# A change to a kernel

A Trainium2 kernel in Tile. Each change is traced through the code before it is run; then its result is given, and at the end why.

## The inputs

From the reference program:

~~~python
D_MODEL = 1024
BATCH = 1
SEQ = 256
DEPTH = 2
N_MIXERS = 2
N_A_LAYERS = (DEPTH + 1) // 2
N_B_LAYERS = DEPTH // 2
HGRN_EXPAND = 128
HGRN_HEADS = D_MODEL // HGRN_EXPAND
HGRN_FDIM = HGRN_HEADS * HGRN_EXPAND
HGRN_IDIM = D_MODEL // HGRN_HEADS
HGRN_CHUNK = 64
ATTN_HEADS = 8
ATTN_HEAD_DIM = D_MODEL // ATTN_HEADS
MOBA_BLOCK = 256
MOBA_TOPK = 3
MOBA_QCHUNK = 32
REL_BUCKETS = 32
REL_MAX_DISTANCE = 1024
D_FF = -(-(8 * D_MODEL) // (3 * 256)) * 256
RMS_EPS = 1e-6
kernel_name = "hgrn2_moba_interleaved_hybrid"
_drawn_inputs = setup_inputs
def setup_inputs(seed: int = 0) -> dict:
    key = jax.random.key(seed)
    ks = jax.random.split(key, 14)
    nrm = lambda k, shape, fan_in: jax.random.normal(k, shape, jnp.float32) * (fan_in ** -0.5)
    gain = lambda k, shape: 1.0 + 0.02 * jax.random.normal(k, shape, jnp.float32)
    return {
        "x": jax.random.normal(ks[0], (BATCH, SEQ, D_MODEL), jnp.float32),
        "norm_mix": gain(ks[1], (DEPTH, D_MODEL)),
        "norm_ffn": gain(ks[2], (DEPTH, D_MODEL)),
        "hgrn_w_in": nrm(ks[3], (N_A_LAYERS, D_MODEL, 2 * HGRN_FDIM + 2 * D_MODEL), D_MODEL),
        "hgrn_lb_logits": 1.0 + 0.1 * jax.random.normal(ks[4], (N_A_LAYERS + 1, HGRN_FDIM), jnp.float32),
        "hgrn_out_norm": gain(ks[5], (N_A_LAYERS, D_MODEL)),
        "hgrn_w_out": nrm(ks[6], (N_A_LAYERS, D_MODEL, D_MODEL), D_MODEL),
        "moba_w_in": nrm(ks[7], (N_B_LAYERS, D_MODEL, 3 * D_MODEL), D_MODEL),
        "moba_w_out": nrm(ks[8], (N_B_LAYERS, D_MODEL, D_MODEL), D_MODEL),
        "rel_bias_table": 0.5 * jax.random.normal(ks[9], (REL_BUCKETS, ATTN_HEADS), jnp.float32),
        "ffn_w13": nrm(ks[10], (DEPTH, D_MODEL, 2 * D_FF), D_MODEL),
        "ffn_w2": nrm(ks[11], (DEPTH, D_FF, D_MODEL), D_FF),
        "final_norm": gain(ks[12], (D_MODEL,)),
    }
def setup_inputs(seed=0):
    import zlib
    import numpy as np
    out = dict(_drawn_inputs(seed))
    spreads = {}
    factors = {'norm_mix': 3.82,
     'norm_ffn': 2.915,
     'hgrn_lb_logits': 6.041,
     'hgrn_out_norm': 4.554,
     'final_norm': 2.883}
    for name, (base, spread) in spreads.items():
        noise = np.random.default_rng([zlib.crc32(name.encode()), seed]).standard_normal(out[name].shape)
        drawn = base * np.exp(spread * noise) if base else spread * noise
        out[name] = __import__('jax').numpy.asarray(drawn.astype(out[name].dtype))
    for name, factor in factors.items():
        out[name] = (out[name] * factor).astype(out[name].dtype)
    return out
~~~

## The kernel

This version passes the check below. Parts that the changes do not touch are left out, as marked.

~~~python
from contextlib import ExitStack
import concourse.bass as bass
import concourse.tile as tile
from concourse import mybir
from concourse._compat import with_exitstack
from concourse.masks import make_identity
FT = mybir.dt.float32
FR = mybir.dt.float32r
I32 = mybir.dt.int32
U8 = mybir.dt.uint8
AF = mybir.ActivationFunctionType
OP = mybir.AluOpType
P = 128
S = 256
D = 1024
DFF = 2816
NH = 8
KT = D // P
FTN = DFF // P
EPS = 1e-6
SCALE = float(P) ** -0.5
MASKED = -1.0e30
MAGIC = 0x5F3759DF
CHUNK = 1024
# ... lines 25 to 31 stand in the diff
def quad(layer, k):
    return [("ffn_w2", layer, k + a, 512 * b, 512) for a, b in ((0, 1), (1, 0), (1, 1), (0, 0))]
def weight_plan():
    plan = []
    def token_major(name, c0):
# ... lines 37 to 42 left out
    def column(name, layer, c0, ks=range(KT)):
        for k in ks:
            plan.append((name, layer, k, c0, P))
# ... lines 46 to 55 left out
    def ffn(layer):
# ... lines 57 to 63 left out
        for j in range(4, FTN):
            column("ffn_w13", layer, P * j)
            column("ffn_w13", layer, DFF + P * j)
            if (j % 2 and 4 < j < FTN - 1) or j == FTN - 2:
                plan.extend(quad(layer, j - 5 + j // (FTN - 2)))
        last = [(k, nh) for k in range(FTN - 4, FTN) for nh in range(2)]
        for k, nh in last if layer else sorted(last, key=lambda p: p[::-1]):
            plan.append(("ffn_w2", layer, k, 512 * nh, 512))
    token_major("hgrn_w_in", 2 * D)
# ... lines 73 to 79 stand in the diff
    for h in range(NH):
        column("moba_w_in", 0, P * h)
        column("moba_w_in", 0, D + P * h)
    all_rows("moba_w_out")
    ffn(1)
# ... lines 85 to 88 left out
class Buf:
    def __init__(self, ring):
        self.ring, self.tile, self.readers, self.writers, self.held = ring, None, [], [], False
    def __getitem__(self, i):
        return self.tile[i]
class Ring:
    def __init__(self, make, bufs):
        self.make, self.bufs, self.past = make, bufs, []
    def new(self, held=False):
# ... lines 98 to 103 stand in the diff
    def new(self, held=False):
        b = Buf(self)
        b.held = held
        return b
    def first(self, order):
        best = None
        for s in self.slots:
            t = None if not s[2] else 0.0 if s[1] is None else order.done(s[1])
            if t is not None and (best is None or t < best[0]):
                best = t, s
        return best
# ... lines 115 to 119 left out
class Order:
# ... lines 121 to 123 left out
    def __init__(self):
        self.clock = {"V": 0.0, "A": 0.0, "G": 0.0, "S": 0.0}
        self.now = 0.0
        self.tile = 0.0
        self.dma = 0.0
        self.wait = {"V": [], "A": [], "G": [], "S": [], "T": []}
        self.seq = 0
    def op(self, eng, cost, fn, reads=(), writes=(), alloc=(), due=0.0, nbytes=0, early=None):
        o = Op()
        o.early = self.EARLY if early is None else early
        o.after, o.lag = None, 0.0
        o.eng, o.cost, o.fn, o.alloc, o.nbytes = eng, cost, fn, tuple(alloc), nbytes
        o.due, o.end, o.seq = self.tile + due, None, self.seq
        self.seq += 1
        deps = []
        for b in reads:
            deps += b.writers
        for b in writes:
            deps += b.readers
        o.deps = [d for d in dict.fromkeys(deps)]
        for b in reads:
            b.readers.append(o)
        for b in tuple(writes) + o.alloc:
            b.writers.append(o)
        self.wait[eng].append(o)
        return o
# ... lines 150 to 222 left out
    def need(self, cond):
        for _ in range(20000):
# ... lines 225 to 235 left out
        raise RuntimeError([(o.eng, o.due, o.fn) for w in self.wait.values() for o in w][:20])
# ... lines 237 to 251 left out
    def flush(self):
        while any(self.wait.values()):
            self.pump()
            self.now += 25.0
def cv(n, fast=False):
    return ((n / 2 if fast else n) + 66) / 0.96
def ca(n, ptr=0):
    return n / 1.2 + 93 + 93 * ptr
def cg(n):
    return 150 + 2.1 * n
def ct(n):
    return 4 * max(n, P) / 2.4 + 3
MM = 109.2
@with_exitstack
def hybrid_trunk(ctx: ExitStack, tc: tile.TileContext, wts, xT, par, gfin, tab, onehot, masks, out):
    nc = tc.nc
    V, A, G, T = nc.vector, nc.scalar, nc.gpsimd, nc.tensor
    ctx.enter_context(tc.manual_schedule())
    sb = ctx.enter_context(tc.tile_pool(name="sb", bufs=1))
    ps = ctx.enter_context(tc.tile_pool(name="ps", bufs=4, space=bass.MemoryType.PSUM))
    dr = ctx.enter_context(tc.tile_pool(name="dr", bufs=1, space=bass.MemoryType.DRAM))
    od = Order()
    rings = {}
    def cut(b, off, *dims):
        t = b.tile if hasattr(b, "ring") else b
        return bass.AP(tensor=t.tensor, offset=t.offset + off, ap=[list(t.ap[0])] + [list(d) for d in dims])
    def ring(tag, shape, bufs, dt=FT):
        if tag not in rings:
            rings[tag] = Ring(lambda: sb.tile(shape, dt, name=tag, tag=tag, bufs=bufs), bufs)
        return rings[tag]
    def new(tag, shape, bufs=1, dt=FT, held=False):
        return ring(tag, shape, bufs, dt).new(held)
    def alias(tag, other, shape, dt=FT):
        o = rings[other]
        rings[tag] = Ring(lambda: sb.tile(shape, dt, name=tag, tag=other, bufs=o.bufs), o.bufs)
        rings[tag].past = o.past
    def lay_out():
        sb.tile([P, 96], FT, name="lead")
        for t in ("whi", "wlo"):
            ring(t, [P, SUB], NSUB, FR).make()
        sb.tile([P, 48], FT, name="gap")
# ... lines 293 to 301 stand in the diff
        return b
    for g in "AB":
        rings["ps" + g] = Ring(lambda g=g: ps.tile([P, 512], FT, name="ps" + g, tag=g, bufs=4), 4)
    def bank(g, held=False):
        return rings["ps" + g].new(held)
# ... lines 307 to 313 left out
    class Mark:
        def __init__(self, end):
            self.end = end
    def wrote(b):
        b.writers = [Mark(od.now)]
    plan = weight_plan()
    RAW, NSUB = 6, 6
    lay_out()
    rings["raw"] = Slots([sb.tile([P, SUB], FT, name=f"raw{i}") for i in range(RAW)])
# ... lines 323 to 334 left out
    subs, at, then = [], 0, []
# ... lines 336 to 339 left out
    for si, (_, n) in enumerate(segs):
# ... lines 341 to 357 left out
    def make_subs(upto):
        while ws["made"] < min(upto, len(subs)):
# ... lines 360 to 366 left out
            src = {"": raws, "D": diffs, "S": raws, "T": sums}[kind][si]
# ... lines 368 to 372 left out
                ws["A"] = od.op("V", cv(n, True), lambda h=h, r=src, n=n: V.tensor_copy(h[:, :n], r[:, :n]), reads=[src], alloc=[h],
                      due=due - 10)
# ... lines 375 to 377 left out
            ov = od.op("V", cv(n), lambda h=h, lo=lo, r=src, o=o, n=n: V.tensor_tensor(
                lo[:, :n], r[:, o:o + n], h[:, :n].bitcast(FT), op=OP.subtract), reads=[src, h], alloc=[lo], due=due + .01)
# ... lines 380 to 392 left out
    diffs, sums, splits = {}, {}, []
# ... lines 394 to 399 left out
        od.op("V", cv(512), lambda: V.tensor_tensor(d.tile, a[:, :512], a[:, 512:], op=OP.subtract), reads=[a], alloc=[d],
              due=due - 1)
# ... lines 402 to 404 left out
        od.op("V", cv(SUB), lambda: V.tensor_tensor(halves(t.tile), halves(a.tile), cut(b, 512, (-512, 2), (1, 512)),
                                                    op=OP.add), reads=[a, b], alloc=[t],
              due=due - 8 if quads[si] == FTN - 6 else due + 1)
        if quads[si] == FTN - 6:
            od.op("V", cv(SUB), lambda: V.tensor_tensor(b.tile, a.tile, b.tile, op=OP.add), reads=[a], writes=[b],
                  due=due - 7).deps.append(loads[si + 1])
            return
        c0 = segs[si][0]
        od.op("G", 1000, lambda: nc.gpsimd.dma_start(b.tile, wts[c0 // CHUNK], accum_op=OP.add), writes=[b],
              nbytes=2 * 524288, due=due + 1)
    class Piece:
        def __init__(self, i, c, n):
            self.i, self.c, self.n = i, c, n
# ... lines 418 to 447 left out
    def mm(o, a, b, start=False, stop=False):
        T.matmul(o, a, b, start=start, stop=stop, skip_group_check=True)
    class X:
        def __init__(self, tag, k, bufs=2):
            self.h = new(f"{tag}h{k}", [P, S], bufs, FR, held=True)
            self.l = new(f"{tag}l{k}", [P, S], bufs, FR, held=True)
# ... lines 454 to 461 left out
        def free(self):
            for b in (self.h, self.l):
                b.held = False
                b.readers.append(Mark(od.now))
    def mm_w(o, w, x, start=False, stop=False):
        mm(o, w.hi, x.hi, start=start)
# ... lines 468 to 470 left out
        mm(o, w.hi, x.lo, stop=stop)
        od.main(MM, 1)
        od.pump()
    def mm_x(o, x, w, tt, start=False, stop=False, cost=2 * MM, tiles=2.0):
# ... lines 475 to 488 left out
    ones = ones128[:, 0:1]
# ... lines 490 to 494 left out
    for _ in range(8):
# ... lines 496 to 498 left out
    od.now = 1000.0
    pv = fixed("pv", [P, 8, KT])
    class Issued:
        def __init__(self, si):
            self.si = si
# ... lines 504 to 507 left out
    od.op("S", 60, lambda: A.dma_start(pv.tile, par), writes=[pv], nbytes=32768, due=-100)
# ... lines 509 to 519 left out
    bt = new("bt", [P, NH * 3 * P])
    bt.tile = bt.ring.make()
    def inside(tag, c0, n, bufs, b=bt):
        turn = [0]
        def make():
            turn[0] += 1
            c = c0 + n * ((turn[0] - 1) % bufs)
# ... lines 527 to 537 stand in the diff
    oh = fixed("oh", [33, NOH])
    tb = fixed("tb", [33, NH])
    V.memset(tb[32:33, :], MASKED)
    for z in (od.op("S", 60, lambda: nc.sync.dma_start(oh.tile, onehot), writes=[oh], nbytes=60000, due=100),
              od.op("S", 60, lambda: nc.sync.dma_start(tb[:32, :], tab), writes=[tb], nbytes=4000, due=100)):
        z.deps.append(Issued(13))
# ... lines 544 to 546 left out
        od.op("A", ca(S, 1), lambda: A.activation(hi.tile, hT[:, k, :], AF.Copy, scale=gain(g)[:, k:k + 1]),
              reads=[h, pv], alloc=[hi], due=due)
        od.op("V", 396, lambda: V.scalar_tensor_tensor(lo.tile, hT[:, k, :], gain(g)[:, k:k + 1], hi.tile.bitcast(FT),
                                                       op0=OP.mult, op1=OP.subtract),
              reads=[h, pv, hi], alloc=[lo], due=due + .1)
    class Stats:
        def __init__(self):
            self.acc = None
        def add(self, fn, n, bs, due):
            if self.acc is None:
                self.acc = a = new("sqacc", [P, 512], 2)
                od.op("A", ca(n), lambda: A.activation(a[:, :n], fn(), AF.Square), reads=bs, alloc=[a], due=due)
            else:
                a = self.acc
                s = new("sq", [P, 512], 2)
# ... lines 562 to 591 stand in the diff
            c = bank(g)
            def spread():
                for tt in range(2):
                    T.transpose(c[:, tt * P:tt * P + P], y[:, tt:tt + 1].to_broadcast([P, P]), ident)
            od.op("T", 220, spread, reads=[y], alloc=[c], due=due, early=700.0)
            self.row = r = new("rrow", [P, S], 2)
            od.op("A", ca(S), lambda: A.activation(r.tile, c[:, :S], AF.Copy), reads=[c], alloc=[r], due=due - 40)
# ... lines 599 to 603 left out
            od.op("V", cv(512), lambda: V.tensor_tensor(t.tile, flat(), row.tile.unsqueeze(1).to_broadcast([P, 2, S]),
                                                        op=OP.mult), reads=[b, row], alloc=[t], due=due)
            od.op("V", cv(512), lambda: V.tensor_tensor(h2, t.tile, h2, op=OP.add), reads=[t], writes=hb[2 * i:2 * i + 2], due=due)
        else:
            od.op("V", cv(512), lambda: V.tensor_tensor(h2, flat(), h2, op=OP.add), reads=[b], writes=hb[2 * i:2 * i + 2], due=due)
# ... lines 609 to 624 left out
        for kk in ks:
# ... lines 626 to 653 left out
    def feature_major(name, layer, c0, x, g):
        b = main_bank(g)
        for k in range(KT):
            mm_w(b[:, :S], piece(name, layer, k, c0, P), x[k], start=(k == 0), stop=(k == KT - 1))
        wrote(b)
        b.held = False
        return b
    st0 = Stats()
    x0 = {k: X("x", k) for k in range(KT)}
    for k in range(KT):
        split_x(x0, k, 0, 8 * k - 5)
    for i in range(4):
# ... lines 666 to 672 stand in the diff
        od.op("V", 80, lambda i=i: V.tensor_tensor(le[:, i], gain(5 + i), lbm.tile, op=OP.subtract), reads=[lbm],
              writes=[le], due=50)
    od.op("A", 110, lambda: A.activation(le.tile, le.tile, AF.Exp), reads=[le], writes=[le], due=50)
    od.op("V", 80, lambda: V.tensor_tensor(lbm.tile, le[:, 0], le[:, 1], op=OP.add), reads=[le], writes=[lbm], due=60)
    od.op("V", 120, lambda: V.reciprocal(lbm.tile, lbm.tile), reads=[lbm], writes=[lbm], due=60)
    od.op("V", 80, lambda: V.tensor_tensor(lb.tile, le[:, 0], lbm.tile, op=OP.mult), reads=[le, lbm], writes=[lb], due=60)
    od.op("V", 80, lambda: V.tensor_scalar(oml.tile, lb.tile, -1.0, 1.0, op0=OP.mult, op1=OP.add), reads=[lb],
          writes=[oml], due=60)
    xs = {k: X("x", k) for k in range(KT)}
# ... lines 682 to 684 left out
        due = 72 + 1.5 * k
        od.op("V", 396, lambda: V.scalar_tensor_tensor(f.tile, hT[:, k, :], gain(0)[:, k:k + 1], st0.row.tile,
                                                       op0=OP.mult, op1=OP.mult), reads=[st0.row, hb[k]],
              alloc=[f], due=due)
        od.op("A", ca(S), lambda: A.activation(hi.tile, f.tile, AF.Copy), reads=[f], alloc=[hi], due=due)
        od.op("V", cv(S), lambda: V.tensor_tensor(lo.tile, f.tile, hi.tile.bitcast(FT), op=OP.subtract),
              reads=[f, hi], alloc=[lo], due=due)
    for k in range(KT):
        scaled_x(k)
    ii = new("ii", [P, 2, D])
    ii.tile = ii.ring.make()
    ii.ring.past.append(ii)
    def evac_i(nh, tt, b):
        od.op("A", ca(512, 1), lambda: A.activation(ii[:, tt, 512 * nh:512 * nh + 512], b[:, :], AF.Copy,
                                                    scale=st0.col[:, tt:tt + 1]),
# ... lines 700 to 705 left out
        od.op("G", 300, lambda t=t: G.memset(t.tile, 0.0), writes=[t], due=0)
    us = {}
    sto = Stats()
    def normed(h, b, due):
        if h:
            return b, lambda: b[:, :S]
        t = new("xsf", [P, S], 3)
# ... lines 713 to 724 stand in the diff
            b = bank("A", held=True)
            r = Ring(lambda: b.tile, 1)
            user = Buf(r)
            user.readers, user.writers = b.readers, b.writers
            r.past.append(user)
            scored[i] = b, r, user
            return b
        b, r, _ = scored[i]
# ... lines 733 to 748 stand in the diff
            b, src = normed(h, b, 6)
            sg = new("sgf", [P, S], 2)
# ... lines 751 to 757 stand in the diff
                  reads=[f], alloc=[k2], due=7)
            for m in (1, 2, 4, 8, 16, 32):
                a, t = self.tot[m], new(f"tot{2 * m}", [P, S // (2 * m)], 2)
                self.tot[2 * m] = t
                def prod(a=a, t=t):
                    v = a.tile.rearrange("p (b z) -> p b z", z=2)
                    G.tensor_tensor(t.tile, v[:, :, 0], v[:, :, 1], op=OP.mult)
                od.op("G", cg(S // (2 * m)), prod, reads=[a], alloc=[t], due=8)
        def query(self, b):
# ... lines 767 to 773 stand in the diff
            od.op("V", cv(S), lambda: V.tensor_tensor(plain(), par(src()), par(sg.tile), op=OP.mult),
                  reads=[b, sg], alloc=[mov], due=6)
            k1, ev = self.k1, self.even
            od.op("G", cg(P), lambda: G.tensor_tensor(
                ev[:, EVEN].rearrange("p (a t) -> p a t", a=2), cut(mov, P, (192, 2), (1, 64)),
# ... lines 779 to 900 stand in the diff
                  reads=[b3], writes=[pm], due=due)
            far = pm.writers[-1]
            def s0e():
                v = b0[:, :384].rearrange("p (a y x) -> p a y x", a=2, y=3)[:, :, 0:3:2]
                V.copy_predicated(pm[:, 0:3:2].rearrange("p a (x z) -> p a z x", z=2),
                                  mk[:, :2 * P].rearrange("p (a z x) -> p a z x", a=2, z=2), v)
            for n, fn in ((P, lambda: take(2, cut(b0, 64, (192, 2), (2, 32), (1, 2)))),
                          (P, lambda: take(4, cut(b, 0, (64, 2), (4, 16), (1, 4)))),
                          (P, lambda: take(8, cut(b, P, (64, 2), (8, 8), (1, 8)))), (S, s0e)):
                od.op("V", cv(n) + 170, fn, reads=[b0, b, mk], writes=[pm], due=due).deps.append(far)
            self.pm = pm
            if before:
                before.result()
# ... lines 914 to 965 stand in the diff
    banks = [main_bank("B") for _ in range(4)]
    for k in range(KT):
        out_rows("hgrn_w_out", 0, k, us, banks, KT, lambda i: residual(i, banks[i], x1, 2, st1, sto.row, 4 * i))
    st1.finish("B", 30)
    REP = 16
    scr = dr.tile([P, NOH], FT, name="scr")
# ... lines 972 to 977 left out
    od.op("A", ca(P), lambda: A.activation(heads(tbh.tile), many, AF.Copy), reads=[tb], alloc=[tbh], due=40)
    od.op("V", cv(P), lambda: V.tensor_tensor(heads(tbl.tile), many, heads(tbh.tile.bitcast(FT)), op=OP.subtract),
          reads=[tb, tbh], alloc=[tbl], due=40)
    od.op("A", ca(NOH), lambda: A.activation(ohr.tile, oh.tile, AF.Copy), reads=[oh], alloc=[ohr], due=40)
# ... lines 982 to 989 left out
    od.op("G", 1000, lambda: G.dma_start(scr, e.tile), reads=[e], writes=[scr_b], nbytes=4 * P * NOH, due=80)
# ... lines 991 to 997 left out
    at = [si for si, (c0, _) in enumerate(segs) if c0 >= c][0] + 26
    tables = [(r, 64, 1, rows(r, 1, 64)) for r in range(0, P, 64)]
    tables += [(r, REP, j, rows(off - r, NOH - 1, REP)) for r in range(0, P, REP) for j, off in ((0, 255), (2, 511))]
    for i, (r, n, j, src) in enumerate(tables):
# ... lines 1002 to 1032 left out
        for half in range(2):
# ... lines 1034 to 1042 left out
    class Strassen:
        def __init__(self, layer, x, stats, main, places, quadrants, turns, also=None):
# ... lines 1045 to 1049 left out
            od.op("V", 80, lambda: V.tensor_scalar(self.minus.tile, stats.col.tile, -1.0, None, op0=OP.mult),
                  reads=[stats.col], alloc=[self.minus], due=20)
# ... lines 1052 to 1086 left out
                od.op("A", ca(512), lambda b=b: A.activation(g.tile, b[:, :], AF.Copy), reads=[b], alloc=[g], due=0)
                b = g
            od.op("V", cv(S), lambda: V.tensor_tensor(s.tile, b[:, :S], row.tile, op=OP.mult),
                  reads=[b, row], alloc=[s], due=due)
            od.op("A", ca(S), lambda: A.activation(s.tile, s.tile, AF.Silu), reads=[s], writes=[s], due=due)
# ... lines 1092 to 1096 left out
                od.op("V", cv(S), lambda: V.tensor_tensor(u[:, c], b[:, S:], s.tile, op=OP.mult), reads=[b, s], due=due,
                      **(dict(writes=[u]) if j % 2 else dict(alloc=[u])))
# ... lines 1099 to 1163 left out
        def early(self, p):
# ... lines 1165 to 1208 left out
    def turned(i, nh):
        b = bank("B")
        def turn():
# ... lines 1212 to 1217 left out
    for nh, tt in ((0, 1), (0, 0), (1, 0), (1, 1)):
# ... lines 1219 to 1224 left out
        q, at = quadrants[tt, nh]
# ... lines 1226 to 1240 left out
    def evac_v(nh, tt, b):
        if tt == 0:
            for h in range(4 * nh, 4 * nh + 4):
# ... lines 1244 to 1247 left out
                o = od.op("V", cv(P) + 60, lambda w=w, c=c: V.scalar_tensor_tensor(
                    w[:, P:], b[:, c], st2.col[:, 0:1], w[:, :P].bitcast(FT), op0=OP.mult, op1=OP.subtract),
                    reads=[b, st2.col, w], writes=[w], due=4)
            return
        od.op("A", ca(512, 1), lambda: A.activation(vv[:, tt, 512 * nh:512 * nh + 512], b[:, :], AF.Copy,
                                                    scale=st2.col[:, tt:tt + 1]), reads=[b, st2.col], writes=[vv], due=4)
    token_major("moba_w_in", 2 * D, x2, "A", evac_v, 1, (("hi", "hi"), ("hi", "lo"), ("lo", "hi")))
# ... lines 1255 to 1261 stand in the diff
        od.op("V", cv(S), lambda: V.tensor_tensor(k.tile, kb[:, :S], st2.row.tile, op=OP.mult), reads=[kb, st2.row],
              alloc=[k], due=4)
        od.op("A", ca(S), lambda: A.activation(kh.tile, k.tile, AF.Copy), reads=[k], alloc=[kh], due=5)
        od.op("A", ca(P), lambda: A.activation(qs[:, :P], q[:, P:], AF.Copy), reads=[q], alloc=[qs], due=5)
        od.op("V", cv(P), lambda: V.tensor_tensor(qs[:, P:], q[:, P:], qs[:, :P].bitcast(FT), op=OP.subtract),
# ... lines 1267 to 1275 left out
        def scores():
            mm(b[:, P:384], qs[:, :P], kh.tile, start=True)
            mm(b[:, P:384], qs[:, P:], kh.tile)
            mm(b[:, P:384], qs[:, :P], kl.tile)
            mm(b[:, :P], q[:, :P], k[:, :P], stop=True)
# ... lines 1281 to 1304 left out
        b3 = bank("B")
        def values():
            w = vsplit[h]
            mm(b3[:, :S], w[:, :P], ph.tile, start=True)
            mm(b3[:, :S], w[:, P:], ph.tile)
            mm(b3[:, :S], w[:, :P], pl.tile)
            mm(b3[:, P:S], vv[:, 1, hs], pt(slice(0, P)), stop=True)
# ... lines 1312 to 1335 left out
    def flip_h(tt, half):
        b = bank("A")
        def turn():
# ... lines 1339 to 1349 left out
    FIN = ((1, 0, 256), (0, 0, 512), (1, 256, 256))
    class Final:
        def __init__(self, tt):
            self.tt = tt
            self.y = new("raw", [P, SUB], RAW)
            self.g = new("raw", [P, SUB], RAW)
            self.s = new("fs", [P, 3], 2)
# ... lines 1357 to 1464 left out
~~~

## The check

Each version is built for the chip and then run in the instruction-level simulator with its race detector on. The run must end, and the outputs must be finite and agree with the reference within bounds. A version can fail by a data race, a semaphore race, a deadlock, NaN or inf, wrong values, a read of memory that it has not written, or a refusal by the build. The simulator fills memory that was never written with NaN and refuses most reads of bytes that still belong to an earlier tile. Tile gives a tile its slot at its first write; tiles of one tag take their slots in the order in which the code first writes them, while other ready work may be reordered; a deadlock over slots is found when the kernel is built.

## Change 1, to the kernel above

~~~diff
--- before.py
+++ after.py
@@ -25,7 +25,6 @@
 SUB = 1024
 FIRST = (512, 512, 512, 512)
 LEVELS = (2, 4, 8, 16)
-JOINT = {4: 20, 8: 24, 16: 32, 32: 48, 64: 0}
 EVEN = slice(56, 56 + P)
 NOH = 640
 BUCKET_STARTS = tuple(range(17)) + (21, 27, 35, 46, 59, 77, 99, 128, 166, 216)
@@ -73,7 +72,9 @@
     for h in range(NH):
         column("hgrn_w_in", 0, D + P * h)
         column("hgrn_w_in", 0, P * h)
-        column("hgrn_w_in", 0, 3 * D + P * h)
+        if h:
+            column("hgrn_w_in", 0, 3 * D + P * h - P)
+    column("hgrn_w_in", 0, 4 * D - P)
     all_rows("hgrn_w_out")
     ffn(0)
     token_major("moba_w_in", 2 * D)
@@ -98,6 +99,14 @@
         b = Buf(self)
         b.held = held
         return b
+class Past(list):
+    def __init__(self, base):
+        self.base = base
+    def __len__(self):
+        return list.__len__(self) + len(self.base)
+    def __getitem__(self, i):
+        n = list.__len__(self)
+        return list.__getitem__(self, i) if -i <= n else self.base[i + n]
 class Slots:
     def __init__(self, tiles):
         self.slots = [[t, None, True] for t in tiles]
@@ -293,9 +302,11 @@
         for k in range(KT):
             for part in "hl":
                 ring(f"x{part}{k}", [P, S], 2, FR).make()
-        for m in (1, 2, 4, 8, 16, 32, 64):
+        for m in (1, 2):
             for part in "qk":
                 ring(f"{part}{m}", [P, S], 2).make()
+        for m in (4, 8, 16, 32, 64):
+            ring(f"kq{m}", [P, 512], 2).make()
     def fixed(tag, shape, dt=FT):
         b = new(tag, shape, 1, dt)
         b.tile = b.ring.make()
@@ -527,11 +538,14 @@
             return b.tile[:, c:c + n]
         rings[tag] = Ring(make, bufs)
         return c0 + n * bufs
-    at = inside("so", 0, S, 3)
-    at = inside("xsf", at, S, 3)
-    at = inside("q128", at + 24, P, 2)
-    at = inside("k128", at + 32, P, 2)
+    inside("so", 0, S, 6)
+    at = inside("xsf", 3 * S, S, 3)
+    at = inside("cross", at + 56, P, 2)
     pm_at = at + 40
+    at = pm_at + 6 * P
+    for m in (4, 8, 16, 32, 64):
+        at = inside(f"tot{m}", at, S // m, 2)
+    small_at = at
     mk = fixed("mk", [P, NMK], U8)
     o = od.op("S", 60, lambda: nc.sync.dma_start(mk.tile, masks), writes=[mk], nbytes=NMK * P, due=65)
     o.deps.append(Issued(11))
@@ -562,30 +576,31 @@
                 od.op("A", ca(n), lambda: A.activation(s[:, :n], fn(), AF.Square), reads=bs, alloc=[s], due=due)
                 od.op("V", cv(n), lambda: V.tensor_tensor(a[:, :n], a[:, :n], s[:, :n], op=OP.add),
                       reads=[s, a], writes=[a], due=due)
-        def add_half(self, i, fn, bs, due):
-            c = slice(i % 2 * S, i % 2 * S + S)
-            if i % 2 == 0:
-                self.part = new(*(("sqacc", [P, 512], 2) if self.acc is None else ("sq", [P, 512], 2)))
-            s = self.part
-            od.op("A", ca(S), lambda: A.activation(s[:, c], fn(), AF.Square), reads=bs if i % 2 == 0 else [*bs, s],
-                  due=due, **(dict(alloc=[s]) if i % 2 == 0 else dict(writes=[s])))
-            if i % 2 and self.acc is None:
-                self.acc = s
-            elif i % 2:
-                a = self.acc
-                od.op("V", cv(512), lambda: V.tensor_tensor(a.tile, a.tile, s.tile, op=OP.add), reads=[s, a], writes=[a],
-                      due=due)
         def finish(self, g, due, pow_cost=500):
             a = self.acc
             b = bank(g)
             od.op("V", cv(S), lambda: V.tensor_tensor(a[:, :S], a[:, :S], a[:, S:], op=OP.add), reads=[a], writes=[a],
                   due=due)
+            self.sums(a, b, due)
+            self.root(b, 0, g, due, pow_cost)
+        def sums(self, a, b, due):
             def sums():
                 for tt in range(2):
                     mm(b[:, tt:tt + 1], a[:, tt * P:tt * P + P], ones, start=(tt == 0), stop=True)
             od.op("T", 430, sums, reads=[a], alloc=[b], due=due, early=700.0)
+        def root(self, b, at, g, due, pow_cost=500):
             v = new("nv", [P, 2], 2)
-            od.op("V", 80, lambda: V.tensor_scalar(v.tile, b[:, :2], 1.0 / D, EPS, op0=OP.mult, op1=OP.add),
+            src = lambda: b[:, :2]
+            if at:
+                t, src = new("sq", [P, 512], 2), lambda: t[:, :2]
+                od.op("A", ca(2 * NH), lambda: A.activation(t[:, :2 * NH], b[:, at:at + 2 * NH], AF.Copy), reads=[b], alloc=[t],
+                      due=due - 40)
+                def total():
+                    for n in (NH, NH // 2, NH // 4):
+                        V.tensor_tensor(t[:, :n], t[:, :n], t[:, n:2 * n], op=OP.add)
+                od.op("V", 400, total, reads=[t], writes=[t], due=due - 40)
+                b = t
+            od.op("V", 80, lambda: V.tensor_scalar(v.tile, src(), 1.0 / D, EPS, op0=OP.mult, op1=OP.add),
                   reads=[b], alloc=[v], due=due - 40)
             self.col = y = new("ny", [P, 2], 4)
             od.op("G", pow_cost, lambda: G.tensor_tensor(y.tile, v.tile, mhalf, op=OP.pow), reads=[v], alloc=[y], due=due)
@@ -666,7 +681,11 @@
         st0.add(lambda i=i: hT[:, 2 * i:2 * i + 2, :].rearrange("p j t -> p (j t)"), 512,
                 [*hb[2 * i:2 * i + 2], x0[2 * i].h], 16 + 8 * i)
     st0.finish("A", 15)
-    lbm, le, lb, oml = (fixed(n, [P, KT]) if n != "le" else fixed(n, [P, 2, KT]) for n in ("lbm", "le", "lb", "oml"))
+    lbm, le, lb, oml = (Buf(None) for _ in range(4))
+    for i, t in enumerate((lbm, lb, oml)):
+        t.tile = bt.tile[:, small_at + KT * i:small_at + KT * i + KT]
+    le.tile = bt.tile[:, small_at + 3 * KT:small_at + 5 * KT].rearrange("p (i k) -> p i k", i=2)
+    assert small_at + 5 * KT <= NH * 3 * P, small_at
     od.op("V", 80, lambda: V.tensor_tensor(lbm.tile, gain(5), gain(6), op=OP.max),
           reads=[pv, x0[3].l], writes=[lbm], due=50)
     for i in range(2):
@@ -713,12 +732,15 @@
         od.op("V", cv(S), lambda: V.tensor_tensor(t.tile, b[:, :S], st0.row.tile, op=OP.mult), reads=[b, st0.row],
               alloc=[t], due=due)
         return t, lambda: t.tile
-    turn = [rings["k16"].make() for _ in range(2)]
-    def alternate():
-        turn.append(turn.pop(0))
-        return turn[1]
-    rings["k16"].make = alternate
-    zeroed = od.op("G", 1400, lambda: [G.memset(t, 0.0) for t in turn], due=0)
+    def two(ring, of=lambda t: t):
+        turn = [of(ring.make()) for _ in range(2)]
+        def alternate():
+            turn.append(turn.pop(0))
+            return turn[1]
+        ring.make = alternate
+        return turn
+    zeros = list(two(rings["q1"]))
+    zeroed = od.op("G", 1400, lambda: [G.memset(t, 0.0) for t in zeros], due=0)
     scored = {}
     def score_bank(h, i):
         if h == 0:
@@ -733,16 +755,17 @@
         u = r.new()
         scored[i] = b, r, u
         return u
+    def part(o, keys, moving, g, start=True, stop=True):
+        T.matmul(o, keys[:, 32 * g:32 * g + 32], moving, start=start, stop=stop, skip_group_check=True,
+                 tile_position=(0, 32 * g))
     class Core:
         def __init__(self, h, before):
             self.h, self.before = h, before
             self.f = new("ff", [P, S], 2)
-            self.so = new("so", [P, S], 3)
-            self.Q = {m: new(f"q{m}", [P, S], 2) for m in (4, 8, 16, 32, 64)}
-            self.even = new("q2", [P, S], 2)
-            self.k1 = new("k1", [P, S], 2)
-            self.K = {m: new(f"k{m}", [P, S], 2) for m in (2, 4, 8, 16, 32)}
-            self.K[64], self.kk = new("k128", [P, P], 2), new("k64", [P, S], 2)
+            self.so = new("so", [P, S], 6)
+            self.KQ = {m: new(f"kq{m}", [P, 512], 2) for m in (4, 8, 16, 32, 64)}
+            self.even, self.k1, self.k2 = new("q2", [P, S], 2), new("k1", [P, S], 2), new("k2", [P, S], 2)
+            self.kz, self.cross = new("q1", [P, S], 2), new("cross", [P, P], 2)
             self.tot = {1: self.f}
         def forget(self, b):
             h, f = self.h, self.f
@@ -751,7 +774,7 @@
             od.op("A", ca(S), lambda: A.activation(sg.tile, src(), AF.Sigmoid), reads=[b], alloc=[sg], due=6)
             od.op("A", ca(S, 2), lambda: A.activation(f.tile, sg.tile, AF.Identity, scale=oml[:, h:h + 1],
                                                       bias=lb[:, h:h + 1]), reads=[sg, oml, lb], alloc=[f], due=6)
-            k1, k2 = self.k1, self.K[2]
+            k1, k2 = self.k1, self.k2
             od.op("A", ca(P), lambda: A.activation(k1[:, :P].rearrange("p (a t) -> p a t", a=2), first(f, 1), AF.Identity,
                                                    scale=-1.0, bias=1.0), reads=[f], alloc=[k1], due=7)
             od.op("A", ca(P), lambda: A.activation(second(k2, 1), second(f, 1), AF.Identity, scale=-1.0, bias=1.0),
@@ -767,7 +790,7 @@
             f = self.f
             b, src = normed(self.h, b, 6)
             sg = new("sgq", [P, S], 3)
-            self.mov = mov = new("mov", [P, 512], 2)
+            self.mov = mov = new("mov", [P, 512], 4)
             plain = lambda: mov[:, P:384].rearrange("p (a z t) -> p a z t", a=2, z=2)
             par = lambda t: t.rearrange("p (a t z) -> p a z t", a=2, z=2)
             od.op("A", ca(S), lambda: A.activation(sg.tile, src(), AF.Sigmoid), reads=[b], alloc=[sg], due=6)
@@ -779,122 +802,113 @@
                 k1[:, :P].rearrange("p (a t) -> p a t", a=2), op=OP.mult), reads=[mov, k1], alloc=[ev], due=8)
             for n, m in enumerate((1, 2, 4, 8, 16, 32, 64)):
                 self.step(m, 9 + 3 * n)
-            self.scores(30)
         def gate(self, b):
             so = self.so
-            b, src = normed(self.h, b, 12)
-            od.op("A", ca(S), lambda: A.activation(so.tile, src(), AF.Sigmoid), reads=[b], alloc=[so], due=12)
+            od.op("A", ca(S), lambda: A.activation(so.tile, b[:, :S], AF.Sigmoid), reads=[b], alloc=[so], due=12)
         def step(self, m, due):
-            Q, K, tot = self.Q, self.K, self.tot[m]
-            if m < 64:
-                k, kn = self.k1 if m == 1 else K[2], K[2]
-                n = P // m
-                bc = lambda z: cut(tot, z, (n + 1 - 2 * z, 2), (2, n // 2), (0, m))
-                if m == 1:
-                    q, pair = self.mov, self.tot[2]
-                    od.op("V", cv(P), lambda: V.tensor_tensor(
-                        cut(q, 0, (385, 2), (64, 2), (2, 32)), cut(q, P, (192, 2), (1, 2), (2, 32)),
-                        cut(tot, 0, (P + 1, 2), (2, 2), (4, 32)), op=OP.mult), reads=[q, tot], writes=[q], due=due)
-                    od.op("V", cv(P), lambda: V.tensor_tensor(
-                        cut(q, 1, (383, 2), (64, 2), (2, 32)), cut(q, 192, (64, 2), (1, 2), (2, 32)),
-                        cut(pair, 0, (64, 2), (1, 2), (2, 32)), op=OP.mult), reads=[q, pair], writes=[q], due=due)
-                    od.op("V", cv(P), lambda: V.tensor_tensor(
-                        first(kn, 1), k[:, :P].rearrange("p (a t) -> p a t", a=2), second(tot, 1), op=OP.mult),
-                        reads=[k, tot], writes=[kn], due=due).deps.append(kn.writers[0])
-                    return
-                elif m == 2:
-                    q, qn = self.mov, Q[4]
-                    of = lambda z: cut(q, 64 * z, (448 - P * z, 2), (2, 32), (1, 2))
-                else:
-                    q, qn = Q[m], Q[2 * m]
-                    of = lambda z: (first, second)[z](q, m)
-                od.op("V", cv(P), lambda: V.tensor_tensor(second(qn, m), of(1), bc(0), op=OP.mult), reads=[q, tot],
-                      alloc=[qn], due=due)
-                o = od.op("A", ca(P), lambda: A.activation(first(qn, m), of(0), AF.Copy), reads=[q], writes=[qn],
-                          due=due + .1)
-                o.deps.append(qn.writers[0])
-                kk, kn = self.kk, K[2 * m]
-                if m == 2:
-                    od.op("V", cv(P), lambda: V.tensor_tensor(first(kk, m), first(k, m), bc(1), op=OP.mult),
-                          reads=[k, tot], alloc=[kk], due=due)
-                    o = od.op("A", ca(P), lambda: A.activation(second(kk, m), second(k, m), AF.Copy), reads=[k],
-                              writes=[kk], due=due + .1)
-                    o.deps.append(kk.writers[0])
-                else:
-                    od.op("V", cv(P), lambda: V.tensor_tensor(first(kk, m), first(kk, m), bc(1), op=OP.mult),
-                          reads=[kk, tot], writes=[kk], due=due)
+            tot, k2 = self.tot[m], self.k2
+            n = P // m
+            if m == 1:
+                q, pair, k = self.mov, self.tot[2], self.k1
+                od.op("V", cv(P), lambda: V.tensor_tensor(
+                    cut(q, 0, (385, 2), (64, 2), (2, 32)), cut(q, P, (192, 2), (1, 2), (2, 32)),
+                    cut(tot, 0, (P + 1, 2), (2, 2), (4, 32)), op=OP.mult), reads=[q, tot], writes=[q], due=due)
+                od.op("V", cv(P), lambda: V.tensor_tensor(
+                    cut(q, 1, (383, 2), (64, 2), (2, 32)), cut(q, 192, (64, 2), (1, 2), (2, 32)),
+                    cut(pair, 0, (64, 2), (1, 2), (2, 32)), op=OP.mult), reads=[q, pair], writes=[q], due=due)
+                od.op("V", cv(P), lambda: V.tensor_tensor(
+                    first(k2, 1), k[:, :P].rearrange("p (a t) -> p a t", a=2), second(tot, 1), op=OP.mult),
+                    reads=[k, tot], writes=[k2], due=due).deps.append(k2.writers[0])
+            elif m == 2:
+                k, q, y, d = k2, self.mov, self.KQ[4], ((2 * m, 64 // m), (1, m))
+                o = od.op("V", cv(P), lambda: V.tensor_tensor(
+                    cut(y, 0, (384 + m, 2), *d), first(k, m), cut(tot, 1, (n - 1, 2), (2, n // 2), (0, m)), op=OP.mult),
+                    reads=[k, tot], alloc=[y], due=due)
+                od.op("V", cv(P), lambda: V.tensor_tensor(
+                    cut(y, S + m, (-P - m, 2), *d), cut(q, 64, (320, 2), (2, 32), (1, 2)),
+                    cut(tot, 0, (n + 1, 2), (2, n // 2), (0, m)), op=OP.mult), reads=[q, tot], writes=[y],
+                    due=due).after = o
+                od.op("A", ca(P), lambda: A.activation(cut(y, m, (384 - m, 2), *d), second(k, m), AF.Copy), reads=[k],
+                      writes=[y], due=due + .1).after = o
+                od.op("A", ca(P), lambda: A.activation(
+                    cut(y, S, (m - P, 2), *d), cut(q, 0, (448, 2), (2, 32), (1, 2)), AF.Copy), reads=[q], writes=[y],
+                    due=due + .1).after = o
+            elif m < 64:
+                x, y, d = self.KQ[m], self.KQ[2 * m], ((2 * m, P // m), (1, m))
+                o = od.op("V", cv(S), lambda: V.tensor_tensor(
+                    cut(y, 0, (S + m, 2), *d), cut(x, 0, (S + m, 2), *d), cut(tot, 1, (-1, 2), (2, n), (0, m)), op=OP.mult),
+                    reads=[x, tot], alloc=[y], due=due)
+                od.op("A", ca(S), lambda: A.activation(cut(y, m, (S - m, 2), *d), cut(x, m, (S - m, 2), *d), AF.Copy),
+                      reads=[x], writes=[y], due=due + .1).after = o
                 if m == 8:
-                    at = lambda t: cut(t, 0, (4 * m, 32 // m), (P + 2 * m, 2), (1, 2 * m))
-                    od.op("A", ca(P), lambda: A.activation(at(kn), at(kk), AF.Copy), reads=[kk], alloc=[kn],
-                          due=due + .2).deps.append(zeroed)
-                    return
-                od.op("A", ca(P), lambda: A.activation(
-                    joint(kn, 2 * m).rearrange("p (b z i) -> p b z i", z=2, i=2 * m),
-                    cut(kk, 0, (4 * m, 32 // m), (P + 2 * m, 2), (1, 2 * m)), AF.Copy), reads=[kk], alloc=[kn], due=due + .2)
-                return
-            self.q128 = q = new("q128", [P, P], 2)
-            Q, k = Q[64], self.kk
-            def last():
-                A.activation(q[:, :64], Q[:, P:192], AF.Copy, scale=tot[:, 3:4])
-                A.activation(q[:, 64:], Q[:, 192:], AF.Copy)
-                A.activation(k[:, :64], k[:, :64], AF.Copy, scale=tot[:, 1:2])
-            od.op("A", 3 * ca(64) + 186, last, reads=[Q, k, tot], writes=[k], alloc=[q], due=due)
+                    kz, e = self.kz, (1, 16)
+                    od.op("A", ca(P), lambda: A.activation(cut(kz, 0, (32, 4), (P + 16, 2), e), cut(y, 0, (32, 4), (400, 2), e),
+                                                           AF.Copy), reads=[y], alloc=[kz], due=due + .2).deps.append(zeroed)
+            else:
+                x, c = self.KQ[64], self.cross
+                od.op("V", cv(P), lambda: V.tensor_tensor(
+                    c.tile.rearrange("p (a t) -> p a t", a=2), cut(x, 0, (P, 2), (1, 64)), cut(tot, 1, (2, 2), (0, 64)),
+                    op=OP.mult), reads=[x, tot], alloc=[c], due=due)
         def scores(self, due):
-            h, Q, K, mov = self.h, self.Q, self.K, self.mov
+            h, KQ, k2, mov = self.h, self.KQ, self.k2, self.mov
             pm = pms[h % 2]
             moff = {2: 2 * P, 4: 3 * P, 8: 4 * P}
             def take(m, src):
                 d = ((2 * m, 64 // m), (1, m))
                 V.copy_predicated(cut(pm, m, (S - m, 2), *d), cut(mk, moff[m], (64, 2), (m, 64 // m), (1, m)), src)
-            def part(o, keys, moving, g, n):
-                T.matmul(o, keys[:, n * g:n * g + n], moving, start=True, stop=True, skip_group_check=True,
-                         tile_position=(0, n * g))
             def level(b, c, m):
-                keys = joint(K[m], m)
+                x = KQ[m]
                 for g in range(4):
-                    z, j, p = g % 2, g // 2, b[32 * g:32 * g + 32, :]
-                    if m == 32:
-                        at, to = m + 96 * z + 64 * j, 2 * P * z + 64 * j + m * (1 - z)
-                        part(p[:, to:to + m], keys, Q[m][:, at:at + m], g, m)
-                    elif m == 16:
+                    p, k = b[32 * g:32 * g + 32, :], 32 * g
+                    z, j = (g % 2, g // 2) if m == 32 else (g // 2, 0)
+                    if m == 16:
                         for z in range(2):
-                            at, to = m + 32 * g + (P - m) * z, 2 * P * z + 32 * g + m * (1 - z)
-                            part(p[:, to:to + m], K[m][:, P * z:P * z + P], Q[m][:, at:at + m], g, 32)
+                            at = 32 * g + m * (1 - z)
+                            part(p[:, 2 * P * z + at:2 * P * z + at + m], self.kz[:, P * z:P * z + P],
+                                 x[:, S - P * z + at:S - P * z + at + m], g)
+                    elif m > 16:
+                        at = 64 * j + m * (1 - z)
+                        part(p[:, 2 * P * z + at:2 * P * z + at + m], x[:, 384 * z:384 * z + P],
+                             x[:, S - P * z + at:S - P * z + at + m], g)
                     else:
-                        part(cut(p, c + 16 * g, (64, 2), (m, 16 // m), (1, m)), keys,
-                             cut(Q[m], m + 32 * g, (P - m, 2), (2 * m, 16 // m), (1, m)), g, 32)
+                        for z in range(2):
+                            part(cut(p, c + 64 * z + 16 * g, (m, 16 // m), (1, m)), x[:, 384 * z:384 * z + P],
+                                 cut(x, S - P * z + k + m * (1 - z), (2 * m, 16 // m), (1, m)), g)
             b0, b, b3 = (score_bank(h, i) for i in range(3))
-            ev, keys, before = self.even, K[64], self.before
+            self.sums, ev, before = b, self.even, self.before
+            earlier = before and before.before
             def products():
                 for a, (c, to) in enumerate(((64, 64), (S, 192))):
                     for g in range(4):
-                        part(cut(b0[32 * g:32 * g + 32, :], to + 16 * g, (64, 2), (1, 16)), K[2][:, a * P:a * P + P],
-                             cut(mov, c + 16 * g, (P, 2), (1, 16)), g, 32)
+                        part(cut(b0[32 * g:32 * g + 32, :], to + 16 * g, (64, 2), (1, 16)), k2[:, a * P:a * P + P],
+                             cut(mov, c + 16 * g, (P, 2), (1, 16)), g)
                 for g in range(4):
                     part(cut(b0[32 * g:32 * g + 32, :], 16 * g, (320, 2), (1, 16)), ones128,
-                         cut(ev, EVEN.start + 16 * g, (64, 2), (1, 16)), g, 32)
+                         cut(ev, EVEN.start + 16 * g, (64, 2), (1, 16)), g)
                 for i, m in enumerate((4, 8)):
                     level(b, P * i, m)
-                for m in (16, 32):
+                for m in (16, 32, 64):
                     level(b3, 0, m)
-                for z in range(2):
-                    to = 2 * P * z + 64 * (1 - z)
-                    part(b3[64 * z:64 * z + 64, to:to + 64], keys, Q[64][:, 64 + 64 * z:P + 64 * z], z, 64)
-                mm(b3[:, P:2 * P], self.kk[:, :P], self.q128.tile, start=True, stop=True)
+                for g in range(4):
+                    keys = self.cross if g < 2 else KQ[64]
+                    part(b3[32 * g:32 * g + 32, P:192], keys, self.cross[:, 64:], g)
+                    part(b3[32 * g:32 * g + 32, 192:S], keys, KQ[64][:, 192:S], g)
+                if earlier:
+                    earlier.squares(b)
                 if before:
                     before.values()
-            reads = [ev, mov, self.kk, self.q128, *K.values(), *Q.values()]
+            reads = [ev, mov, k2, self.kz, self.cross, *KQ.values()]
             kw = dict(reads=reads, alloc=[b0, b, b3]) if h else dict(reads=reads, writes=[b0, b, b3])
             if before:
                 before.b4 = score_bank(h - 1, 3)
-                kw["reads"] += [ii, before.pm]
+                kw["reads"] += [ii, before.pm] + ([earlier.sq] if earlier else [])
                 kw["alloc"].append(before.b4)
             if h == 0:
                 for t in (b0, b, b3):
                     od.op("A", ca(384), lambda t=t: A.activation(t[:, :3 * P], pm.tile.rearrange("p a t -> p (a t)"), AF.Copy),
                           reads=[pm], alloc=[t], due=due - 25)
-            o = od.op("T", 1600, products, due=due, early=2800.0, **kw)
-            o.lag = 1200.0
+            o = od.op("T", 1600, products, due=due, early=2800.0 if h < 4 else 1500.0, **kw)
+            o.lag = 1200.0 if h < 4 else 600.0
             if h == 0:
                 o.deps += b0.writers[:1] + b.writers[:1] + b3.writers[:1]
             od.op("A", ca(3 * P), lambda: A.activation(pm.tile.rearrange("p a t -> p (a t)"), b3[:, :3 * P], AF.Copy),
@@ -914,52 +928,86 @@
         def values(self):
             pm, b4 = self.pm, self.b4
             hs = slice(self.h * P, self.h * P + P)
-            mm(b4[:, :S], ii[:, 0, hs], pm[:, 0:2, :].rearrange("p a t -> p (a t)"), start=True)
-            mm(b4[:, P:S], ii[:, 1, hs], pm[:, 2, :], stop=True)
+            for g in range(4):
+                part(b4[32 * g:32 * g + 32, :S], ii[:, 0, hs], pm[:, 0:2, :].rearrange("p a t -> p (a t)"), g, stop=False)
+            for g in range(4):
+                part(b4[32 * g:32 * g + 32, P:S], ii[:, 1, hs], pm[:, 2, :], g, start=False)
+        def squares(self, b):
+            for tt in range(2):
+                for g in range(4):
+                    c = 384 + 2 * self.h + tt
+                    part(b[32 * g:32 * g + 32, c:c + 1], self.sq[:, P * tt:P * tt + P], ones, g)
         def finish(self):
-            self.b4 = score_bank(self.h, 3)
-            od.op("T", ct(S) + ct(P), self.values, reads=[ii, self.pm], alloc=[self.b4], due=0)
+            self.b4, b, last = score_bank(self.h, 3), self.sums, self.before
+            def values():
+                self.values()
+                last.squares(b)
+            od.op("T", 700, values, reads=[ii, self.pm, last.sq], writes=[b], alloc=[self.b4], due=0,
+                  early=700.0)
             self.result()
+            od.op("T", 300, lambda: self.squares(b), reads=[self.sq], writes=[b], due=0)
         def result(self):
             h, so, b4 = self.h, self.so, self.b4
-            due = 30
+            due = 14
             us[h] = X("x", h)
             hi, lo = us[h].h, us[h].l
             u = new("u", [P, S], 3)
             od.op("V", 396, lambda: V.scalar_tensor_tensor(u.tile, b4[:, :S], gain(4)[:, h:h + 1], so.tile, op0=OP.mult,
                                                            op1=OP.mult), reads=[b4, so], alloc=[u], due=due)
-            sto.add_half(h, lambda: b4[:, :S], [b4], due)
+            self.sq = sq = new("sq", [P, 512], 2)
+            od.op("A", ca(S), lambda: A.activation(sq[:, :S], b4[:, :S], AF.Square), reads=[b4], alloc=[sq], due=due)
             od.op("A", ca(S), lambda: A.activation(hi.tile, u.tile, AF.Copy), reads=[u], alloc=[hi], due=due)
             od.op("V", cv(S), lambda: V.tensor_tensor(lo.tile, u.tile, hi.tile.bitcast(FT), op=OP.subtract),
                   reads=[u, hi], alloc=[lo], due=due)
     for i, (tag, n, pad) in enumerate((("sgf", S, 16), ("ff", S, 48), ("mov", 512, 56))):
         sb.tile([P, pad], FT, name=f"gap{i}")
         ring(tag, [P, n], 2).make()
+    r, turn = rings["mov"], []
+    r.bufs = 4
+    def four(make=r.make):
+        turn.append(len(turn) % 4)
+        return make() if turn[-1] < 2 else sb.tile([P, 512], FT, name="yt", tag="yt", bufs=2)
+    r.make = four
     first = lambda b, m: cut(b, 0, (P + m, 2), (2 * m, 64 // m), *[(1, m)][:m - 1])
-    joint = lambda b, m: b[:, JOINT[m]:JOINT[m] + P]
     second = lambda b, m: cut(b, m, (P - m, 2), (2 * m, 64 // m), *[(1, m)][:m - 1])
     c = None
     for h in range(NH):
-        c = Core(h, c)
+        last, c = c, Core(h, c)
         xx = xs if h else x0
         c.forget(feature_major("hgrn_w_in", 0, D + P * h, xx, "B"))
         c.query(feature_major("hgrn_w_in", 0, P * h, xx, "B"))
-        c.gate(feature_major("hgrn_w_in", 0, 3 * D + P * h, xx, "B"))
+        if last:
+            last.gate(feature_major("hgrn_w_in", 0, 3 * D + P * (h - 1), xs, "B"))
+        c.scores(22 if h else 30)
         if h == 0:
             for k in range(KT):
                 x0[k].free()
+    c.gate(feature_major("hgrn_w_in", 0, 3 * D + P * (NH - 1), xs, "B"))
     c.finish()
+    for k in range(KT):
+        xs[k].free()
+    sto.root(c.sums, 384, "A", 40)
     for b, _, u in scored.values():
         b.readers += u.readers + u.writers
         b.held = False
-    for k in range(KT):
-        xs[k].free()
-    sto.finish("A", 40)
+    rings["mov"].bufs = 2
     ring("yt", [P, 2, S], 2)
     for n, m in enumerate((1, 2, 4, 8, 16, 32, 64)):
-        alias(f"hh{n}", f"q{m}", [P, S], FR)
-        alias(f"hl{n}", f"k{m}", [P, S], FR)
+        if m < 4:
+            alias(f"hh{n}", f"q{m}", [P, S], FR)
+            alias(f"hl{n}", f"k{m}", [P, S], FR)
+            continue
+        pair = []
+        def half(i, pair=pair, m=m, turn=None):
+            if not pair:
+                pair += [sb.tile([P, 512], FR, name=f"kq{m}", tag=f"kq{m}", bufs=2) for _ in range(2)]
+            turn.append(turn.pop(0))
+            return pair[turn[0]][:, S * i:S * i + S]
+        for i, hl in enumerate("hl"):
+            rings[f"h{hl}{n}"] = r = Ring(lambda i=i, half=half, turn=[0, 1]: half(i, turn=turn), 2)
+            r.past = Past(rings[f"kq{m}"].past)
     alias("lg", "mov", [P, 512])
+    alias("kf", "ff", [P, S])
     alias("pt", "sq", [P, 512])
     x1 = {k: X("x", k) for k in range(KT)}
     st1 = Stats()
@@ -1255,7 +1303,7 @@
     ao = {}
     def attend(h, qb, kb):
         hs = slice(h * P, h * P + P)
-        q, k = new("sgf", [P, S], 2), new("ff", [P, S], 2)
+        q, k = new("sgf", [P, S], 2), new("kf", [P, S], 2)
         kh, kl, qs, ph, pl = (rings[f"hl{i}"].new() for i in range(1, 6))
         od.op("V", 396, lambda: V.scalar_tensor_tensor(q.tile, qb[:, :S], SCALE, st2.row.tile, op0=OP.mult, op1=OP.mult),
               reads=[qb, st2.row], alloc=[q], due=2)
~~~

### Trace

**1. The hunks in order.**
- `JOINT` goes.
- `weight_plan`: the gate column block moves one head later.
- `Past`: a list read through to a base list.
- `lay_out`: q/k rings 4 to 64 become `kq{m}` [P,512].
- `inside`: "so" gets 6 slots, "cross" and `tot4..64` go into `bt`.
- `Stats`: `add_half` goes; `sums` and `root` are split out of `finish`.
- `lbm`, `le`, `lb`, `oml` move into `bt`.
- - `two` makes both "q1" tiles and alternates them; `zeroed` zeroes them.
- `Core`: `KQ`, `kz`, `cross`; `step`, `scores`, `values`, `squares`, `finish`, `result` rewritten.
- Main loop: gates delayed, "mov" widened with "yt", `sto.root(c.sums, 384, ...)`.
- - `hh`/`hl` rings for m from 4 to 64 become halves of `kq`; "kf" aliases "ff".

**2. Weight order.** Does use follow the plan? For h=0 the plan gives D and 0. For h=1 it gives D+128, 128, 3D. For h=7 it gives D+896, 896, 3D+768; then `4 * D - P` = 3D+896. The loop calls forget, query, then `last.gate(... 3 * D + P * (h - 1), xs ...)`, and after the loop the gate for NH-1. These match. Gate 0 now uses `xs`, already scaled, so dropping `normed` in `gate` is consistent.

**3. `bt` layout.** "so" covers 0..1535. "xsf" covers 768..1535 and overlaps so slots 3 to 5. "cross" covers 1592..1847, `pm_at`=1888, `at`=2656. The totals take 2(64+32+16+8+4)=248, so `small_at`=2904; +40=2944, under 3072. Does the xsf overlap bite? `normed` returns early for `if h:`, so there xsf is read only for head 0; `scaled_x` reads it too, to build `xs`. Slot 3 of so is first written by gate 3, during head 4, and `bt` is one tile, so its dependencies order the two. It closes there.

**4. `step`, m=2.** y=KQ[4]. Keys at 0+4b and 386+4b come from `first(k,2)`, with tot at 1+2b and 64+2b. Queries at 258+4b and 128+4b come from mov at 64 and 384. The copies fill 2+4b, 384+4b, 256+4b and 130+4b. All 512 columns are written once. The removed code used the same sources and factors.

**5. `step`, m=8, and the ends.** n=16; the destination is 0+16b+i and 264+16b+i, b<16, with last element 264+240+7=511. Factors are tot[1+2b] and tot[2b], b<16, reaching 31 of 32 entries. The copies fill 8+16b and 256+16b. `kz` takes y at 32a and 400+32a into 32a and 144+32a; the other 16-column runs stay zero from `zeros`, ordered by `deps.append(zeroed)`. At m=64, cross is x[0:64]·tot[1] and x[128:192]·tot[3], the same products as before.

**6. `scores`.** Level 4, g=1, z=1: keys x[:,416:448], moving x at 160, output at c+80 on rows 32..63. Level 16: z=0 writes 32g+16, z=1 writes 256+32g. Level 32, g=1: z=1, keys at 416, moving 128..159, output 256..287. Level 64, g=3: z=1, moving 128..191, output 256..319. Cross: columns 128..191 and 192..255. Every level's targets equal the removed ones. Level 4 and 8 rows outside the wanted blocks are finite extras left out by the same `copy_predicated` mask.

**7. `values` in four column tiles.** Can one `start` wipe another's bits? On trn2 the Trainium skill's PSUM page clears bits over the bank for the quadrants written only. Each g owns one quadrant; the second `part` with `start=False` adds onto bits its own first part set on P..S. No accumulation is lost.

**8. `squares`.** Columns 384+2h+tt of bank 1, outside the 0..255 used by levels 4 and 8. Heads 0..5 are written in the products of heads 2..7; 6 and 7 in `finish`. All 16 columns 384..399 are therefore written in PSUM before `root` is due to read, and `c.sums` is head 7's Buf. Each is a single start/stop write, so no accumulation is at stake. Bank release follows `sto.root`, so its reader is carried over.

**9. `root`, the new branch.** The lines are
`t, src = new("sq", [P, 512], 2), lambda: t[:, :2]`
`od.op("A", ca(2 * NH), lambda: A.activation(t[:, :2 * NH], b[:, at:at + 2 * NH], AF.Copy), reads=[b], alloc=[t], ...)`
and, at the end of the `if`, `b = t`.
When does the lambda run? `op` stores `o.fn` and ends with `self.wait[eng].append(o)`; it never calls `fn` and never pumps. Nothing between that call and `b = t` pumps either: a `def total`, another `od.op`, then the rebinding. So the activation is emitted after `root` has rebound `b`.
The lambda does not bind `b` as a default; it closes over the local name. At emission `b` is the "sq" Buf `t`, while `reads=[b]` was evaluated earlier with the PSUM Buf. The dependency list is right, the operand is not.

**10. What that operand reads.** The instruction becomes activation from `t[:, 384:400]` into `t[:, :16]`. `t` is a fresh "sq" tile, given its slot by this very write. Has anything written its columns 384..399 under this tile? No: this is its first instruction. The slot's older contents belong to previous "sq" tiles; `result` writes only `sq[:, :S]`, while `add` earlier wrote whole tiles. So the bytes belong to an earlier tile, or were never written. In either case the read is illegal. Is the branch taken? `sto.root(c.sums, 384, "A", 40)` has at=384, so yes, once, on every schedule. `finish` passes 0 and skips it, so st0 is unaffected.

**11. Remaining places.** "mov" turns 0,1 use mov and 2,3 use yt, four live for eight heads; yt is taken later under its own tag. The `kq` halves need 2×512 columns under the same tag and shape. `.after`, `Ring.new` and the slot choice stand in lines left out, so their exact behaviour cannot be closed here. Nothing printed there shows a certain fault.

**12. Weighing.** The geometry and ordering checked above hold. The late-bound `b` in `root` is certain: the per-head sums are never fetched from PSUM, and a new tile is read at columns nobody wrote. The forecast is that the version will fail at that activation, as a read of bytes that are unwritten or still another tile's, before NaN or wrong values could reach the output. A cycle or refusal in unseen scheduling code is only possible, and ranks below it.

Verdict before the run: it reads memory that it has not written, or goes out of bounds (chance of passing: 4 in 100).

### Result

The version read memory that it had not written, or went out of bounds.

~~~text
RuntimeError: Attempt to read data for sbuf tensor sq_2358 (id: 296) accessed memory that's potentially conflicting with
  - sq_257 (line 289, id: 54)
~~~

## Trying a fix

Steps 9 and 10 found this fault. The tile `sq_2358` of the message is the new "sq" tile that the activation in `root` reads as its own source, and `sq_257` is an earlier holder of those bytes. A repair must keep the PSUM buffer under a name that `b = t` does not rebind.

~~~diff
--- before.py
+++ after.py
@@ -594,5 +594,5 @@
             if at:
                 t, src = new("sq", [P, 512], 2), lambda: t[:, :2]
-                od.op("A", ca(2 * NH), lambda: A.activation(t[:, :2 * NH], b[:, at:at + 2 * NH], AF.Copy), reads=[b], alloc=[t],
+                od.op("A", ca(2 * NH), lambda b=b: A.activation(t[:, :2 * NH], b[:, at:at + 2 * NH], AF.Copy), reads=[b], alloc=[t],
                       due=due - 40)
                 def total():
~~~

The default `b=b` fixes the operand to the PSUM buffer when the lambda is made, so the copy reads columns 384 to 399, which `squares` fills, and writes the new tile before reading it. The later `b = t` then only steers the dependency of the scaling. The risk is a second fault behind this one, in the new slot turns of "mov" or "kq" or in the bank's release, which the stopped run had not reached or compared. Chance of passing: 77 in 100.

The patched version passed the check.

The patch cures the fault: the copy now takes the 16 sums from PSUM, and nothing of the change is given up. The run, not made on a chip, bears out the try's reading of `sq_2358`. Its phrase "had not reached or compared" holds only in part: the copy's `reads=[b]` puts head 7's products among its `deps`, so the heads' turns of "mov" and "kq" had been emitted, as long as the queue code in the lines left out keeps to `deps`. No other printed place shows the slip.

## Why change 1 failed

The rule that decides the case is the check's refusal to read bytes that still belong to an earlier tile; the code brings the read about. Before the change `finish` queued its scaling with a `b` that nothing rebound, so the late lookup did no harm.

On a chip (not run) the copy would take stale SBUF columns instead of the sums, so the norm factor would be wrong: harm, not only a checker's objection.

The trace in hindsight. The forecast was right. Step 9 decided it, with "So the activation is emitted after `root` has rebound `b`", and step 10 carried it to `t[:, 384:400]`. A false statement, though nothing rests on it: step 11 counts `Ring.new` among the lines left out, but its three body lines stand as context at the head of the diff's `Past` hunk. Step 10 left open whether the bytes were another tile's or unwritten; the message settles it as an earlier tile's. Step 3's ordering of "so" over "xsf" because "`bt` is one tile" rests on dependency tracking that the printed code does not show; the failing and the patched version share that code, and the passing run shows no fault there.

To carry over. When an instruction is queued as a lambda and emitted later, check whether any name it closes over is rebound afterwards in the same function; a dependency list evaluated at the call can be right while the operand is not.
